# Hybrid state-space block and latent attention with split-precision matmuls

A Trainium2 kernel in Tile, and a series of changes to it. Each change is traced through the code, then its result is given.

The kernel runs a state-space layer (`ssm`) and then a 16-head latent-attention layer (`mla`), and most float32 matmul operands are split into a `hi` and a `lo` float32r part, multiplied in three passes. Weights come through `self.wq`: a request loads and splits later entries into rotating `hi` and `lo` slots, three of each (the pool line of `hi` is among those left out), with ScalarE writing `hi` and VectorE writing `lo`. In `mla`, each head's feed of generators (projections, gate tiles `zt`, output steps) is interleaved by `sched` with timed pieces (`score`, `fetch`, `turn`, `product`), sorted by threshold. `defer` and `tick` postpone work, mostly VectorE's, by a few yields, and inside the inner `manual_schedule` block the engines keep the order of the code. Data dependencies and slot reuse are synchronised by the framework.

## The inputs

The reference program's inputs, by name, type and shape:

~~~text
x: float32 [1, 512, 1024]
norm_w: float32 [2, 1024]
final_norm_w: float32 [1024]
ssm_in_w: float32 [1, 1024, 6176]
ssm_conv_w: float32 [1, 4, 4096]
ssm_conv_b: float32 [1, 4096]
ssm_dt_bias: float32 [1, 32]
ssm_A_log: float32 [1, 32]
ssm_D: float32 [1, 32]
ssm_norm_w: float32 [1, 2048]
ssm_out_w: float32 [1, 2048, 1024]
mla_in_w: float32 [1, 1024, 2752]
mla_q_norm_w: float32 [1, 384]
mla_kv_norm_w: float32 [1, 256]
mla_uq_w: float32 [1, 384, 3072]
mla_ukv_w: float32 [1, 256, 4096]
mla_out_w: float32 [1, 2048, 1024]
fox_in_w: float32 [0, 1024, 8208]
fox_f_bias: float32 [0, 16]
fox_out_w: float32 [0, 2048, 1024]
dil_in_w: float32 [0, 1024, 10240]
dil_out_w: float32 [0, 1024, 1024]
~~~

## The kernel

This version passes the check below. Parts that the changes do not touch are left out, as marked.

~~~python
import functools
import itertools
from contextlib import ExitStack
import numpy as np
import concourse.bass as bass
import concourse.tile as tile
from concourse import mybir
F32 = mybir.dt.float32
F32R = mybir.dt.float32r
AF = mybir.ActivationFunctionType
ALU = mybir.AluOpType
P = 128
T = 512
D = 1024
KD = D // P
NCH = T // P
EPS = 1e-6
NG = 8
NH = 32
MH = 16
QL, KVL = 384, 256
SCALE = 192.0 ** -0.5
C_CW, C_CB, C_NW0, C_NW1, C_FW, C_SNW, C_D, C_QW, C_KW = 0, 128, 160, 168, 176, 184, 200, 216, 219
C_N = 221
K_ID, K_TRIU, K_SLOW, K_ONES, K_MASK, K_COS, K_SIN = 0, 128, 256, 384, 512, 1024, 1536
K_N = 2048
U_IN, U_OUT0, U_M1, U_MZ, U_OUT1 = 0, 48, 64, 70, 86
S0P = (13.82, 14.2, 15.4, 15.6, 17.62)
SU = (0.64, 1.42)
P0 = (6.0, 6.8, 11.91, 15.25, 17.25, 24.88, 34.5)
P1 = (1.0, 2.4, 3.8, 12.0, 18.2)
GN = 16.84
G7 = 33.0
SF = (0.6, 1.0, 2.0, 3.2, 8.0)
SC = (0.0, 0.1, 0.18, 0.28, 0.55)
TU = (0.08, 0.17, 0.47, 0.57)
PR = (0.35, 0.45, 0.74, 0.94)
ZS = 0.8
KO = (4, 4, 4, 8, 10)
MID = 4
NU = 1
LA = (3, 1)
OA = 2
SQ = 2
class Later:
    def __init__(self, fn, lag):
        self.fn, self.lag, self.done = fn, lag, False
    def now(self):
        if not self.done:
            self.done = True
            self.fn()
class SSD:
    def __init__(self, net, g, L, ys):
        self.net, self.nc, self.wk, self.g, self.L, self.ys = net, net.nc, net.wk, g, L, ys
        self.st = net.st.pop(g)
        tri = lambda ap: ap.rearrange("p (c h) -> p c h", c=NCH)
        self.dt, self.dend, self.dtot = tri(net.dt[:]), tri(net.dend), tri(net.dtot)
        self.xw = self.wk.tile([P, 3, 4, 64], F32, tag="xw", name=net.nm("xw"), bufs=1)
        self.xdt = []
    def cb(self):
        nc, net, wk, v = self.nc, self.net, self.wk, self.nc.vector
        B, C = self.st["B"], self.st["C"]
        ch = lambda ap: ap.rearrange("p (c s) -> p c s", c=NCH)
# ... lines 64 to 67 left out
        self.BT = wk.tile([P, 3 * P], F32, tag="BT", name=net.nm("BT"), bufs=1)
        nc.scalar.copy(self.BT[:], pb[:, :3 * P])
        pc = net.ssd_aux()
        for c in range(NCH):
            s = slice(c * P, (c + 1) * P)
            nc.tensor.matmul(pc[:, s], B[:, s], C[:, s], start=True, stop=True)
        cb = wk.tile([P, T], F32, tag="cb", name=net.nm("cb"), bufs=2)
        v.tensor_tensor(ch(cb[:]), ch(pc[:]), net.triu[:, None, :].to_broadcast([P, NCH, P]), op=ALU.mult)
        for L in self.L:
            v.tensor_tensor(L[:], L[:], cb[:], op=ALU.mult)
    def x(self, j):
        nc, net, wk, v = self.nc, self.net, self.wk, self.nc.vector
        x = self.st[f"x{j}"]
        px = net.ssd_aux()
        for c in range(NCH):
# ... lines 83 to 85 left out
        xp = wk.tile([P, NCH, 2, 64], F32, tag="xdt", name=net.nm("xdt"), bufs=2)
# ... lines 87 to 91 left out
    def states(self):
# ... lines 93 to 99 left out
        for c in range(3):
            s = wk.tile([P, 4, 64], F32, tag=f"S{c}", name=net.nm("S"), bufs=1)
# ... lines 102 to 108 left out
    def y(self):
        nc, net, wk, v, g = self.nc, self.net, self.wk, self.nc.vector, self.g
        C = self.st["C"]
        yds, yos, Es = [], [], []
        for j in range(2):
            E = wk.tile([P, T], F32, tag="E", name=net.nm("E"), bufs=2)
# ... lines 115 to 125 left out
        for j in range(2):
            yd = net.ps.tile([P, T], F32, tag="yd", name=net.nm("yd"), bufs=2)
# ... lines 128 to 133 left out
        for j in range(2):
            E, yo, yd = Es[j], yos[j], yds[j]
            y = net.o16.tile([P, T], F32, tag="o", name=net.nm("y"))
            v.tensor_tensor(E[:, P:], yo[:, P:], E[:, P:], op=ALU.mult)
            d = net.cols[:, C_D + 2 * g + j:C_D + 2 * g + j + 1]
            v.scalar_tensor_tensor(y[:], self.st[f"x{j}"][:], d, yd[:], op0=ALU.mult, op1=ALU.add)
            v.tensor_tensor(y[:, P:], y[:, P:], E[:, P:], op=ALU.add)
            v.tensor_tensor(y[:], y[:], self.st[f"z{j}"][:], op=ALU.mult)
            self.ys.append(y)
class Net:
    def __init__(self, ctx, tc, t):
        self.ctx, self.tc, self.nc, self.t = ctx, tc, tc.nc, t
        self.n = 0
    def nm(self, s):
        self.n += 1
        return f"{s}_{self.n}"
    def build(self):
        tc, nc, ctx = self.tc, self.nc, self.ctx
        pool = lambda name, bufs, **k: ctx.enter_context(tc.tile_pool(name=name, bufs=bufs, **k))
# ... lines 153 to 155 left out
        self.wlo = pool("wlo", 3)
        self.act = pool("act", 8)
        self.o16 = pool("o16", 16)
        self.nrm = pool("nrm", 1)
        self.res = pool("res", 8)
# ... lines 161 to 163 left out
        self.cols = const.tile([P, C_N], F32, name="cols")
        self.ident = const.tile([P, P], F32, name="ident")[:]
        self.rows = const.tile([P, 2 * NH], F32, name="rows")
        self.phase, self.group, self.before, self.head = "", [], [], None
        self.wqueue = nc.sync
        self.wq = []
        self.wpos = self.wload = 0
        self.wraws = []
        self.wready = {}
        self.later, self.wlater, self.cuts = [], [], {}
        for g in range(NG):
            for i in range(6):
                self.wq.append(("w", U_IN + 6 * g + i))
        for i in range(16):
            self.wq.append(("w", U_OUT0 + i))
        for i in range(6):
            self.wq.append(("w", U_M1 + i))
        self.wq += [("w", U_MZ + i) for i in range(3)] + [("ua", 0), ("w", U_MZ + 3), ("ub", 0), ("uc", 0), ("w", U_MZ + 4)]
        out = [("w", U_OUT1 + i) for i in range(16)]
        for h in range(14):
            j = h // 2 + 1
            self.wq.append(("ub" if h % 2 else "ua", j))
            self.wq.append(("w", U_MZ + 5 + h) if h < 11 else out.pop(0))
            if h % 2:
                self.wq.append(("uc", j))
        self.wq += out
        with tc.tile_pool(name="ps_s", bufs=1, space=bass.MemoryType.PSUM) as ps, \
                tc.tile_pool(name="ssm", bufs=2) as wk:
            self.ps, self.wk = ps, wk
            self.ssm()
        with tc.tile_pool(name="ps_m", bufs=1, space=bass.MemoryType.PSUM, reuse_waits="tile") as ps, \
                tc.tile_pool(name="mla", bufs=2, reuse_waits="tile") as wk:
            self.ps, self.wk = ps, wk
            with tc.manual_schedule(engines={mybir.EngineType.SP}):
                self.mla()
    lagging = False
    def defer(self, fn, lag=1):
        e = Later(fn, lag)
        if self.lagging:
            self.later.append(e)
        else:
            e.now()
        return e
    def tick(self):
        for e in list(self.later):
            e.lag -= 1
            if e.lag <= 0:
                e.now()
        self.later = [e for e in self.later if not e.done]
    look = 1
    def link(self, ins, others):
        for o in () if self.lagging else others:
            self.tc.add_manual_dep(ins.ins, o.ins.name, mybir.DependencyInfo(
                mybir.DependencyClass.NoSync, mybir.DependencyReason.DATA), reason="table order")
    def table(self):
        if self.phase != "E":
            pre = self.nc.scalar.preload_act_table_set("natural_log_exp_and_others")
            self.link(pre, self.group)
            self.phase, self.group, self.head = "E", [pre], pre
    def E(self, out, in_, func, **k):
        self.table()
        i = self.nc.scalar.activation(out, in_, func, **k)
        self.link(i, [self.head])
        self.group.append(i)
        return i
    def S(self, out, in_, **k):
        if self.phase != "S":
            self.before = self.group
            self.phase, self.group = "S", []
        i = self.nc.scalar.activation(out, in_, AF.Silu, **k)
        self.link(i, self.before)
        self.group.append(i)
        return i
    def sched(self, feed, pieces=()):
        pieces = sorted(pieces, key=lambda p: p[0])
        done = 0.0
        for cost in feed:
            done += cost
            self.tick()
            while pieces and pieces[0][0] <= done:
                pieces.pop(0)[1]()
        for _, fn in pieces:
            fn()
    def weight(self, kind, idx):
        key = (kind, idx)
        self.prefetch(self.wq.index(key) + 1 + self.look)
        w, e = self.wready.pop(key)
        e.now()
        return w
    def prefetch(self, want):
        while self.wlater:
            self.wlater.pop(0).now()
        while self.wload < min(want + 1, len(self.wq)):
            self.wraws.append(self.load_weight(*self.wq[self.wload]))
            self.wload += 1
        while self.wpos < min(want, len(self.wq)):
            w = list(self.split_weight(self.wraws.pop(0)))[-1]
            self.wready[self.wq[self.wpos]] = w, self.wlater[-1]
            self.wpos += 1
    def load_weight(self, kind, idx):
        n = {"w": 1024, "ua": 1024, "ub": 640, "uc": 512}[kind]
        raw = self.wraw.tile([P, n], F32, tag="raw", name=self.nm("raw"))
        self.wqueue.dma_start(raw[:], self.t[kind][idx])
        return raw
    def split_weight(self, raw, cuts=()):
        nc = self.nc
        n = raw.shape[1]
        hi = self.whi.tile([P, n], F32R, tag="hi", name=self.nm("whi"))
        lo = self.wlo.tile([P, n], F32R, tag="lo", name=self.nm("wlo"))
        for a, b in zip((0, *cuts), (*cuts, n)):
            nc.scalar.copy(hi[:, a:b], raw[:, a:b])
            self.wlater.append(self.defer(functools.partial(
                nc.vector.tensor_tensor, lo[:, a:b], raw[:, a:b], hi[:, a:b].bitcast(F32), op=ALU.subtract)))
            yield
        yield hi, lo
    def mm(self, n=T):
        return self.ps.tile([P, n], F32, tag="mm", name=self.nm("mm"), bufs=3)
    def passes(self, w, xh, xl, ks, base=0):
        hi, lo = w
        seq = []
        for k in range(ks):
            c = slice(base + k * P, base + (k + 1) * P)
            seq += [(hi[:, c], xh[k][:]), (hi[:, c], xl[k][:]), (lo[:, c], xh[k][:])]
        return seq
    def gemm(self, ps, w, xh, xl, ks, base=0):
        seq = self.passes(w, xh, xl, ks, base)
        for i, (a, b) in enumerate(seq):
            self.nc.tensor.matmul(ps, a, b, start=i == 0, stop=i == len(seq) - 1)
            if i % 6 == 5 and i < len(seq) - 1:
                yield 6 * 0.216
    def gemm2(self, ps, ws, xh, xl, ks):
        seqs = [self.passes(w, xh, xl, ks) for w in ws]
        for k in range(ks):
            for p, seq in zip(ps, seqs):
                for i in range(3 * k, 3 * k + 3):
                    self.nc.tensor.matmul(p, seq[i][0], seq[i][1], start=i == 0, stop=i == 3 * ks - 1)
            yield 6 * 0.216
    def run(self, g):
        for _ in g:
            self.tick()
    def split(self, src, tagp, pool, n=T, tag=None):
        nc = self.nc
        hi = pool.tile([P, n], F32R, tag=tagp + "h", name=self.nm(tagp + "h"))
        lo = pool.tile([P, n], F32R, tag=tagp + "l", name=self.nm(tagp + "l"))
        nc.scalar.copy(hi[:], src)
        nc.vector.tensor_tensor(lo[:], src, hi[:].bitcast(F32), op=ALU.subtract)
        return hi, lo
    def rstd_of(self, pssum, n, pool=None, tags=("r0", "rt", "rr")):
        nc, pool = self.nc, pool or self.nrm
        r0 = pool.tile([P, T], F32, tag=tags[0], name=self.nm("r0"))
        t = pool.tile([P, T], F32, tag=tags[1], name=self.nm("rt"))
        r = pool.tile([P, T], F32, tag=tags[2], name=self.nm("rr"))
        self.E(r0[:], pssum, AF.Ln, scale=1.0 / n)
        self.E(r0[:], r0[:], AF.Exp, scale=-0.5)
        nc.vector.scalar_tensor_tensor(t[:], pssum, -0.5 / n, r0[:], op0=ALU.mult, op1=ALU.mult)
        nc.vector.tensor_tensor(t[:], t[:], r0[:], op=ALU.mult)
        nc.vector.scalar_tensor_tensor(r[:], t[:], 1.5, r0[:], op0=ALU.add, op1=ALU.mult)
        return r
    def eps_of(self, n):
        nc = self.nc
        if n not in self.epst:
            e = self.const.tile([P, 1], F32, name=f"eps{n}")
            nc.vector.memset(e[:], EPS * n / P)
            self.epst[n] = e
        return self.epst[n][:, 0:1]
    epst = None
    def sumsq(self, tiles, n, pstag, pool=None, tags=("r0", "rt", "rr"), after=None):
        nc = self.nc
        acc = None
        for x in tiles:
            sq = self.nrm.tile([P, T], F32, tag="sq", name=self.nm("sq"), bufs=SQ)
# ... lines 335 to 337 left out
            if acc is None:
                acc = self.nrm.tile([P, T], F32, tag="sqa", name=self.nm("sqa"))
# ... lines 340 to 343 left out
        hi = pool.tile([P, T], F32R, tag=tags[0], name=self.nm("sqh"))
        lo = pool.tile([P, T], F32R, tag=tags[1], name=self.nm("sql"))
        nc.scalar.copy(hi[:], acc[:])
        nc.vector.tensor_tensor(lo[:], acc[:], hi[:].bitcast(F32), op=ALU.subtract)
        ps = self.ps.tile([P, T], F32, tag=pstag, name=self.nm("pssq"), bufs=self.bufs[pstag])
# ... lines 349 to 351 left out
    def ssm(self):
# ... lines 353 to 356 left out
        aux = lambda: self.ps.tile([P, T], F32, tag="aux", name=self.nm("aux"), bufs=3)
        col = lambda i: self.cols[:, i:i + 1]
        nw = self.const.tile([P, KD], F32, name="nw")
# ... lines 360 to 363 left out
        raws = [self.wraw.tile([P, D], F32, tag="raw", name=self.nm("raw")) for _ in range(2)]
        self.wload = 2
        for k in range(KD):
            x = self.res.tile([P, T], F32, tag="res", name=self.nm("x"))
# ... lines 368 to 373 left out
        wdt = wk.tile([P, KD, NH], F32, name="wdt", bufs=1)
        nc.sync.dma_start(wdt[:], t["wdt"])
        nc.sync.dma_start(self.ident, t["con"][:, K_ID:K_ID + P])
        con = wk.tile([P, 3, P], F32, name="con", bufs=1)
# ... lines 378 to 381 left out
        self.onesr = self.const.tile([P, P], F32R, name="onesr")
# ... lines 383 to 385 left out
        for k in range(KD):
            a = self.o16.tile([P, T], F32R, tag="o", name=self.nm("vh"))
            b = self.o16.tile([P, T], F32R, tag="o", name=self.nm("vl"))
# ... lines 389 to 401 left out
        def norm0():
            pss = self.sumsq([x[:] for x in self.xs], D, "aux", after=last)
            box.append(self.rstd_of(pss, D))
# ... lines 405 to 410 left out
        def scaled():
            k = len(uh)
            u = wk.tile([P, T], F32, tag="u", name=self.nm("u"), bufs=3)
            nc.vector.scalar_tensor_tensor(u[:], self.xs[k][:], col(C_NW0 + k), r[:], op0=ALU.mult, op1=ALU.mult)
            a, b = self.split(u[:], "a", self.act)
            uh.append(a)
            ul.append(b)
# ... lines 418 to 443 left out
    def out_half(self, o, half, base, resid):
# ... lines 445 to 450 left out
        def add(m, ps):
            if half == 0:
                r = self.res.tile([P, T], F32, tag="res", name=self.nm("res"))
                nc.sync.dma_start(r[:], resid[m])
                self.part.append(r)
            r = self.part[m]
            nc.vector.tensor_tensor(r[:], ps[:], r[:], op=ALU.add)
# ... lines 458 to 468 left out
    def ssm_dt(self, wdt, aux, vh, vl, r):
        nc, wk, t = self.nc, self.wk, self.t
        w4 = wk.tile([P, KD, 4, NH], F32R, name="w4", bufs=1)
# ... lines 472 to 480 left out
        small = lambda name, n=P, bufs=1: wk.tile([P, n], F32, name=name, tag=name, bufs=bufs)
        d0 = wk.tile([P, T], F32, name="d0", tag="u", bufs=3)
# ... lines 483 to 487 left out
        d1 = wk.tile([P, NCH, 4, NH], F32, name="d1", tag="u", bufs=3)
# ... lines 489 to 513 left out
        a4 = wk.tile([P, NCH, 4, NH], F32, name="a4", tag="u", bufs=3)
# ... lines 515 to 524 left out
        acT = wk.tile([P, T], F32, name="acT", tag="u3", bufs=1)
        eac = wk.tile([P, T], F32, name="eac", tag="u2", bufs=1)
        nc.scalar.copy(acT[:], pa[:])
        self.E(eac[:], acT[:], AF.Exp)
        self.ac_d = self.dram.tile([NH, T], F32, name="ac_d")
        self.ea_d = self.dram.tile([NH, T], F32, name="ea_d")
# ... lines 531 to 546 left out
    def ssm_in(self, g, uh, ul, early):
# ... lines 548 to 550 left out
        for i, (name, ct) in enumerate((("B", 16 + g), ("C", 24 + g), ("x0", 2 * g), ("x1", 2 * g + 1),
# ... lines 552 to 555 left out
            if g == 0 and i in (3, 4):
                ps = self.ps.tile([P, T], F32, tag="yd", name=self.nm("yd"), bufs=2)
# ... lines 558 to 565 left out
            else:
                yield from self.gemm(ps[:], w, xh, xl, KD)
            wait.append(functools.partial(self.ssm_evac, g, i, name, ct, ps, r, out))
            if r is None or r() is not None:
                self.flush()
# ... lines 571 to 573 left out
    def flush(self, n=8):
        while self.wait and n:
            self.wait.pop(0)()
            n -= 1
    def ssm_evac(self, g, i, name, ct, ps, r, out):
        nc, wk = self.nc, self.wk
        col = lambda i: self.cols[:, i:i + 1]
        o = wk.tile([P, T], F32, tag=name, name=self.nm(name), bufs=2)
        out[name] = o
        src = ps
        if r is not None:
            src = o if i >= 4 else wk.tile([P, T], F32, tag="u", name=self.nm("raw"), bufs=3)
# ... lines 586 to 593 left out
    def silus(self, g):
        for n in ("B", "C", "x0", "x1", "z0", "z1"):
            o = self.st[g][n]
            self.S(o[:], o[:])
    def lexp(self, g):
# ... lines 599 to 601 left out
        for h in range(4):
            hh = 4 * g + h
            L = wk.tile([P, T], F32, tag="L", name=self.nm("L"), bufs=4)
# ... lines 605 to 615 left out
    def gnorm(self, g, ys):
        pss = self.sumsq([y[:] for y in ys], 256, "aux")
        r = self.rstd_of(pss, 256)
        for j, y in enumerate(ys):
            self.nc.vector.scalar_tensor_tensor(y[:], y[:], self.cols[:, C_SNW + 2 * g + j:C_SNW + 2 * g + j + 1], r[:],
                                                op0=ALU.mult, op1=ALU.mult)
        return ys
    def bank(self, name):
        return self.ps.tile([P, T], F32, tag="b", name=self.nm(name), bufs=8)
    def mla(self):
# ... lines 626 to 630 left out
        con = wk.tile([P, K_N - K_MASK], F32, name="con2", bufs=1)
        nc.sync.dma_start(con[:], t["con"][:, K_MASK:])
        self.mask, self.cosT, self.sinT = con[:, 0:T], con[:, T:2 * T], con[:, 2 * T:3 * T]
        hd = self.dram.tile([NCH, P, D], F32, name="hd")
        turned = hd[:].rearrange("c (j a) d -> a (c j) d", a=32)
        vh, vl = [], []
        for k in range(KD):
            h = self.h[k]
            a = self.act.tile([P, T], F32R, tag="ah", name=self.nm("vh"))
            b = self.act.tile([P, T], F32R, tag="al", name=self.nm("vl"))
# ... lines 641 to 646 left out
        for i in range(6):
# ... lines 648 to 653 left out
            if i >= 2:
                for k in (2 * i - 4, 2 * i - 3):
                    ht = wk.tile([P, T], F32, tag="ph", name=self.nm("ht"))
# ... lines 657 to 662 left out
            while pend and i >= NU:
                o = self.o16.tile([P, T], F32, tag="o", name=self.nm("cq"))
                v.tensor_tensor(o[:], pend.pop(0)[:], r1[:], op=ALU.mult)
                cq.append(o)
        def swap(raw):
            sw = wk.tile([P, T], F32, tag="rsw", name=self.nm("rsw"), bufs=1)
            for i in range(4):
                j = i ^ 1
                nc.gpsimd.dma_start(sw[32 * i:32 * i + 32, :], raw[32 * j:32 * j + 32, :])
            return sw
        def rope(raw, sw):
            v.tensor_tensor(raw[:], raw[:], self.cosT, op=ALU.mult)
            v.tensor_tensor(sw[:], sw[:], self.sinT, op=ALU.mult)
            v.tensor_tensor(raw[:], raw[:], sw[:], op=ALU.add)
            return raw
        lo, hi = slice(0, 64), slice(64, 128)
        zt = []
        F = [{"w": []} for _ in range(8)]
        def settle(f):
            for e in f["w"]:
                e.now()
            f["w"] = []
        def zgemm(i):
            w = self.weight("w", U_MZ + i)
            ps = self.bank("mm")
            yield from self.gemm(ps[:], w, vh, vl, KD)
            z = self.o16.tile([P, T], F32, tag="o", name=self.nm("z"))
            v.tensor_tensor(z[:], ps[:], r1[:], op=ALU.mult)
            zt.append(z)
            yield 8 * 0.216
        def zsilu(m):
            for i in range(4 * m, 4 * m + 4):
                self.S(zt[i][:], zt[i][:])
            if m:
                self.table()
        def ksplit(src):
            k = wk.tile([P, 2, T], F32R, tag="k", name=self.nm("k"))
            nc.scalar.copy(k[:, 0], src)
            return k, self.defer(functools.partial(
                v.tensor_tensor, k[:, 1], src, k[:, 0].bitcast(F32), op=ALU.subtract))
        def qsplit(src):
            a = wk.tile([P, T], F32R, tag="qh", name=self.nm("qh"))
            b = wk.tile([P, T], F32R, tag="ql", name=self.nm("ql"))
            nc.scalar.copy(a[:], src)
            return (a, b), self.defer(functools.partial(
                v.tensor_tensor, b[:], src, a[:].bitcast(F32), op=ALU.subtract))
        def front_a(j):
            f = F[j]
            w = self.weight("ua", j)
            ps = self.bank("mm")
            yield from self.gemm(ps[:], w, qh, ql, 3)
            raw = wk.tile([P, T], F32, tag="rraw", name=self.nm("rraw"), bufs=1)
            nc.scalar.copy(raw[:], ps[:])
            sw = swap(raw)
            yield 0.2
            ps = self.bank("mm")
            yield from self.gemm(ps[:], w, qh, ql, 3, 384)
            f["q", 0], e = qsplit(ps[:])
            f["w"].append(e)
            yield 0.2
            ps = self.bank("mm")
            yield from self.gemm(ps[:], w, kh, kl, 2, 768)
            f["k", 0], e = ksplit(ps[:])
            f["w"].append(e)
            s1 = wk.tile([P, T], F32R, tag="s1", name=self.nm("s1"), bufs=1)
            s2 = wk.tile([P, T], F32R, tag="s2", name=self.nm("s2"), bufs=2)
            f["r", 0], f["r", 1] = s1, s2
            def casts():
                er.now()
                nc.scalar.copy(s1[lo, :], raw[lo, :])
                nc.scalar.copy(s2[hi, :], raw[hi, :])
            def rests():
                ea.now()
                v.tensor_tensor(s1[hi, :], raw[lo, :], s1[lo, :].bitcast(F32), op=ALU.subtract)
                v.tensor_tensor(s2[lo, :], raw[hi, :], s2[hi, :].bitcast(F32), op=ALU.subtract)
            er = self.defer(functools.partial(rope, raw, sw), 3)
            ea = self.defer(casts, 4)
            f["w"].append(self.defer(rests, 5))
            yield 1.3
        def front_b(j):
            f = F[j]
            w = self.weight("ub", j)
            ps = self.bank("mm")
            yield from self.gemm(ps[:], w, qh, ql, 3)
            f["q", 1], e = qsplit(ps[:])
            f["w"].append(e)
            yield 0.2
            ps = self.bank("mm")
            yield from self.gemm(ps[:], w, kh, kl, 2, 384)
            f["k", 1], e = ksplit(ps[:])
            f["w"].append(e)
            yield 1.3
        def front_v(j):
            f = F[j]
            wh, wl = self.weight("uc", j)
            f["v"] = []
            for half in range(2):
                ps = self.bank("mm")
                for c2 in range(2):
                    c = 2 * half + c2
                    s = slice(c * P, (c + 1) * P)
                    seq = []
                    for k in range(2):
                        wc = slice(k * 256, k * 256 + 256)
                        seq += [(kh[k][:, s], wh[:, wc]), (kh[k][:, s], wl[:, wc]), (kl[k][:, s], wh[:, wc])]
                    for i, (a, b) in enumerate(seq):
                        nc.tensor.matmul(ps[:, c2 * 256:(c2 + 1) * 256], a, b, start=i == 0, stop=i == 5)
                va = wk.tile([P, T], F32R, tag="va", name=self.nm("va"), bufs=3)
                vb = wk.tile([P, T], F32R, tag="vb", name=self.nm("vb"), bufs=3)
                nc.scalar.copy(va[:], ps[:])
                f["w"].append(self.defer(functools.partial(
                    v.tensor_tensor, vb[:], ps[:], va[:].bitcast(F32), op=ALU.subtract)))
                f["v"].append((va, vb))
                yield 1.3
        pd = [self.dram.tile([T, T], F32, name=f"pd{i}") for i in range(2)]
        def score(h, b):
# ... lines 779 to 785 left out
            if b:
                seq = [(qa, kk[:, 0]), (qa, kk[:, 1]), (qb, kk[:, 0]), (r, k1), (r, k2)]
                for k, (x, y) in enumerate(seq):
                    nc.tensor.matmul(ps[:, :n], x[:, s], y[:, :n], start=k == 0, stop=k == 4)
            else:
                both = ps[:, :2 * P].rearrange("p (a t) -> p a t", a=2)
                nc.tensor.matmul(both, qa[:, s], kk[:, :, :P], start=True, stop=False)
                nc.tensor.matmul(ps[:, :P], qb[:, s], kk[:, 0, :P], start=False, stop=False)
                nc.tensor.matmul(both, r[:, s], k12[:, :, :P], start=False, stop=True)
            p = self.res.tile([P, n], F32, tag="res", name=self.nm("p"))
            st = wk.tile([P, 4], F32, tag="st", name=self.nm("st"), bufs=8)
            mask = self.mask[:, T - n:]
            if b == 0:
                v.tensor_tensor(p[:], ps[:, P:2 * P], mask, op=ALU.add)
                mask = p[:]
            v.tensor_tensor_reduce(p[:], ps[:, :n], mask, -SCALE, 3.0e38, ALU.add, ALU.min, st[:, 0:1])
            p_exp = self.defer(functools.partial(
                self.E, p[:], p[:], AF.Exp, scale=-1.0, bias=st[:, 0:1], accum_out=st[:, 1:2]))
            def finish():
                p_exp.now()
                v.reciprocal(st[:, 2:3], st[:, 1:2])
                v.tensor_scalar(p[:], p[:], st[:, 2:3], None, op0=ALU.mult)
                pb = wk.tile([P, T], F32, tag="pb", name=self.nm("pb"))
                v.transpose(pb[:, :n], p[:])
                turned = pd[h % 2][:].rearrange("(j a) q -> a j q", a=32)
                for i in range(4):
                    q = b * P + 32 * i
                    nc.sync.dma_start(turned[:, :n // 32, q:q + 32],
                                      pb[32 * i:32 * i + 32, :n].rearrange("a (j q) -> a j q", q=32))
# ... lines 815 to 818 left out
        def fetch(h):
            while ends:
                ends.pop(0).now()
            for kb in range(NCH):
                n = T - kb * P
                if h % 2:
                    g = ("sqa", "r0", "rt", "sq")[kb]
                    pl = self.nrm.tile([P, T], F32R, tag=g, name=self.nm("pl"), bufs=SQ if g == "sq" else 1)
                else:
                    pl = wk.tile([P, n], F32R, tag=f"pl{kb}", name=self.nm("pl"), bufs=1)
# ... lines 829 to 831 left out
        def turn(h, kb):
            n = T - kb * P
            pl = back[h, kb]
            ph = wk.tile([P, T], F32R, tag="ph", name=self.nm("ph"))
            nc.scalar.copy(ph[:, :n], pl.bitcast(F32))
            e = self.defer(functools.partial(
                v.tensor_tensor, pl, pl.bitcast(F32), ph[:, :n].bitcast(F32), op=ALU.subtract))
            parts[h].append((ph, pl, e))
        def product(h, kb):
            f, i, n = F[h // 2], h % 2, T - kb * P
            if kb == 0:
# ... lines 843 to 848 left out
            s = slice((kb % 2) * 256 + i * P, (kb % 2) * 256 + (i + 1) * P)
            seq = [(va[:, s], ph[:, :n]), (vb[:, s], ph[:, :n]), (va[:, s], pl[:, :n])]
            for k, (x, y) in enumerate(seq):
                nc.tensor.matmul(po[:, kb * P:], x, y, start=kb == 0 and k == 0, stop=kb == NCH - 1 and k == 2)
            if kb == NCH - 1:
                v.tensor_tensor(zt[h][:], po[:], zt[h][:], op=ALU.mult)
        def chain(*gs):
            for g in gs:
                yield from g
        self.hh = []
        def out0():
            yield from self.out_tok(zt, 0, hd)
        def norm(tiles, n, cw):
            at = (wk, ("qh", "ql", "s2"))
            pss = self.sumsq([x[:] for x in tiles], n, "b", *at)
            r = self.rstd_of(pss, n, *at)
            hs, ls = [], []
            for i, x in enumerate(tiles):
                v.scalar_tensor_tensor(x[:], x[:], col(cw + i), r[:], op0=ALU.mult, op1=ALU.mult)
                a = wk.tile([P, T], F32R, tag="ch", name=self.nm("ch"), bufs=5)
                b = wk.tile([P, T], F32R, tag="cl", name=self.nm("cl"), bufs=5)
                nc.scalar.copy(a[:], x[:])
                v.tensor_tensor(b[:], x[:], a[:].bitcast(F32), op=ALU.subtract)
                hs.append(a)
                ls.append(b)
            return hs, ls
        def steps(h):
            return [functools.partial(score, h, b) for b in range(NCH)] + [functools.partial(fetch, h)]
        outg = out0()
        self.run(zgemm(0))
        qh, ql = norm(cq[:3], QL, C_QW)
        self.run(zgemm(1))
        kh, kl = norm(cq[3:5], KVL, C_KW)
        self.run(zgemm(2))
        kr = rope(cq[5], swap(cq[5]))
        k12 = wk.tile([P, 2, T], F32R, name="k12", bufs=1)
        k1, k2 = k12[:, 0], k12[:, 1]
        lo, hi = slice(0, 64), slice(64, 128)
        nc.scalar.copy(k1[lo, :], kr[lo, :])
        nc.scalar.copy(k2[hi, :], kr[hi, :])
        v.tensor_tensor(k2[lo, :], kr[lo, :], k1[lo, :].bitcast(F32), op=ALU.subtract)
        v.tensor_tensor(k1[hi, :], kr[hi, :], k2[hi, :].bitcast(F32), op=ALU.subtract)
        fa = front_a(0)
        self.run(itertools.islice(fa, 4))
        self.run(zgemm(3))
        zsilu(0)
        self.run(fa)
        E = mybir.EngineType
        with self.tc.manual_schedule(engines={E.SP, E.DVE, E.Activation, E.Pool}):
            self.lagging, self.look = True, 2
            self.sched(chain(front_b(0), front_v(0), zgemm(4)), list(zip(SF, steps(0))))
            for h in range(MH):
                feed, cost = [], 0.0
                j = h // 2 + 1
                if h < 14:
                    feed.append(front_a(j) if h % 2 == 0 else front_b(j))
                    cost += 5.2 if h % 2 == 0 else 5.9
                if h < 11:
                    feed.append(zgemm(5 + h))
                    cost += 5.2
                if h >= 11:
                    k = KO[h - 11]
                    feed.append(itertools.islice(outg, k))
                    cost += 1.3 * k
                if h % 2 and h < 14:
                    feed.append(front_v(j))
                at = SC if h + 1 < MH else ()
                pieces = [(x * cost, fn) for x, fn in zip(at, steps(h + 1))]
                pieces += [(x * cost, functools.partial(turn, h, b)) for b, x in enumerate(TU)]
                pieces += [(x * cost, functools.partial(product, h, b)) for b, x in enumerate(PR)]
                if h < 13 and h % 4 == 3:
                    pieces.append((ZS * cost, functools.partial(zsilu, h // 4 + 1)))
                if h == 10:
                    pieces.append((0.8 * cost, functools.partial(self.cut, zt, 0, 4)))
                self.sched(chain(*feed), pieces)
            self.run(outg)
            self.run(self.out_tok(zt, 1, None))
    def cut(self, o, half, n):
        done = self.cuts.setdefault(half, [])
        while len(done) < min(n, 8):
            src = o[8 * half + len(done)][:]
            a = self.act.tile([P, T], F32R, tag="ah", name=self.nm("ah"))
            b = self.act.tile([P, T], F32R, tag="al", name=self.nm("al"))
            self.nc.scalar.copy(a[:], src)
            done.append((a, b, self.defer(functools.partial(
                self.nc.vector.tensor_tensor, b[:], src, a[:].bitcast(F32), op=ALU.subtract))))
    def out_tok(self, o, half, hd):
        nc, wk, v, t = self.nc, self.wk, self.nc.vector, self.t
        self.cut(o, half, OA)
        hl = self.cuts[half]
        if half:
            self.fw = [wk.tile([P, T], F32, tag=g, name=self.nm("fw"), bufs=1) for g in ("rraw", "rsw")]
            for n in range(2):
                nc.sync.dma_start(self.fw[n][:], t["fw"][:, n * T:(n + 1) * T])
            ss = [wk.tile([P, 16], F32, name=f"ss{c}", bufs=1) for c in range(NCH)]
            ed = wk.tile([P, 1], F32, name="epsd", bufs=1)
            v.memset(ed[:], EPS)
        def step(ps, c, w, n, ks, start, stop, a=0, b=T):
            hi, lo = w
            s = slice(c * P, (c + 1) * P)
            seq = []
            for q, k in enumerate(ks):
                m = slice(q * T + a, q * T + b)
                x, y, e = hl[k]
                e.now()
                seq += [(x[:, s], hi[:, m]), (y[:, s], hi[:, m]), (x[:, s], lo[:, m])]
            for i, (x, y) in enumerate(seq):
                nc.tensor.matmul(ps[:, a:b], x, y, start=start and i == 0, stop=stop and i == 5)
        def done(ps, c, n, a=0, b=T):
            r = self.hh[c][n]
            v.tensor_tensor(r[:, a:b], ps[:, a:b], r[:, a:b], op=ALU.add)
            if half == 0:
                return
            st = ss[c]
            sq = self.nrm.tile([P, T], F32, tag="sq", name=self.nm("sqt"), bufs=SQ)
            m = 2 * n + (a > 0)
            nc.scalar.activation(sq[:, a:b], r[:, a:b], AF.Square, scale=D ** -0.5, accum_out=st[:, m:m + 1])
            if n == 0:
                v.tensor_tensor(st[:, 1:2], st[:, 0:1], ed[:], op=ALU.add)
            elif b < T:
                v.tensor_tensor(st[:, 1:2], st[:, 1:2], st[:, m:m + 1], op=ALU.add)
            else:
                x, sm = st[:, m:m + 1], st[:, 1:2]
                self.E(st[:, 4:5], x, AF.Ln, bias=sm)
                self.E(st[:, 5:6], st[:, 4:5], AF.Exp, scale=-0.5)
                v.tensor_scalar(st[:, 6:7], x, sm, -0.5, op0=ALU.add, op1=ALU.mult)
            v.tensor_tensor(r[:, a:b], r[:, a:b], self.fw[n][:, a:b], op=ALU.mult)
            if n == 1 and b == T:
                v.scalar_tensor_tensor(st[:, 7:8], st[:, 5:6], st[:, 6:7], st[:, 5:6], op0=ALU.mult, op1=ALU.mult)
                v.scalar_tensor_tensor(st[:, 8:9], st[:, 7:8], 1.5, st[:, 5:6], op0=ALU.add, op1=ALU.mult)
                r0, r1 = self.hh[c]
                nc.scalar.activation(r0[:], r0[:], AF.Copy, scale=st[:, 8:9])
                nc.sync.dma_start(t["out"][c, :, 0:T], r0[:])
                v.tensor_scalar(r1[:], r1[:], st[:, 8:9], None, op0=ALU.mult)
                nc.scalar.dma_start(t["out"][c, :, T:D], r1[:])
        for n in range(2):
            last = half == 1 and n == 1
            cuts = [(c, 0, T) for c in range(NCH)]
            if last:
                cuts[-1:] = [(NCH - 1, 0, T // 2), (NCH - 1, T // 2, T)]
            ps = [self.bank("ot") for _ in cuts]
            base = U_OUT1 + 8 * half + 4 * n
            for u in range(2 if last else 4):
                w = self.weight("w", base + u)
                self.cut(o, half, 2 * u + 2 + OA)
                if half == 0 and n == 0 and u == 2:
                    for _, _, e in hl:
                        e.now()
                    for c in range(NCH):
                        r = [self.o16.tile([P, T], F32, tag="o", name=self.nm("hr")) for _ in range(2)]
                        for m in range(2):
                            nc.sync.dma_start(r[m][:], hd[c, :, m * T:(m + 1) * T])
                        self.hh.append(r)
                for q, (c, a, b) in zip(ps, cuts):
                    step(q, c, w, n, (2 * u, 2 * u + 1), u == 0, u == 3, a, b)
                    if b == T:
                        yield 1.3
                    if u == 3:
                        done(q, c, n)
                if half == 0 and n == 1:
                    self.cut(o, 1, 2 * u + 2)
            if last:
                w2, w3 = self.weight("w", base + 2), self.weight("w", base + 3)
                for q, (c, a, b) in zip(ps, cuts):
                    step(q, c, w2, n, (4, 5), False, False, a, b)
                    step(q, c, w3, n, (6, 7), False, True, a, b)
                    done(q, c, n, a, b)
                    yield 2.6
def hybrid_ssd_mla_kernel(tc, t):
    with ExitStack() as ctx, tc.manual_schedule(engines={mybir.EngineType.PE}):
        Net(ctx, tc, t).build()
def _constants():
# ... lines 1021 to 1029 left out
    con[:, K_COS:K_COS + T] = np.tile(np.cos(ang), (4, 1))
# ... lines 1031 to 1033 left out
def _layout(x, norm_w, final_norm_w, ssm_in_w, ssm_conv_w, ssm_conv_b, ssm_dt_bias, ssm_A_log, ssm_D,
            ssm_norm_w, ssm_out_w, mla_in_w, mla_q_norm_w, mla_kv_norm_w, mla_uq_w, mla_ukv_w, mla_out_w, **_):
    def tiles(w):
        k, n = w.shape
        return w.reshape(k // P, P, n // P, P).transpose(2, 1, 0, 3).reshape(n // P, P, k)
# ... lines 1039 to 1044 left out
    mi = np.asarray(mla_in_w)[0]
    rope = mi[:, 640:704]
    m1 = tiles(np.concatenate([mi[:, :640], rope, rope], 1))
    mz = tiles(mi[:, 704:])
    mo = np.asarray(mla_out_w)[0].reshape(2, 4, 2, P, 2, 512).transpose(0, 4, 1, 3, 2, 5).reshape(16, P, 1024)
# ... lines 1050 to 1054 left out
    kn = lambda i: flat(ukv[:, :, 0, i])
    ua = np.concatenate([flat(uq[..., 128:].transpose(0, 1, 3, 2, 4)), qn(0), kn(0)], 2)
    ub = np.concatenate([qn(1), kn(1)], 2)
    uc = flat(ukv[:, :, 1].transpose(0, 1, 3, 2, 4))
# ... lines 1059 to 1070 left out
def kernel(**inputs):
# ... lines 1072 to 1076 left out
    for name, arr in a.items():
        t[name] = nc.dram_tensor(f"in_{name}_dram", arr.shape, F32, kind="ExternalInput").ap()
    t["out"] = nc.dram_tensor("out_0_dram", (NCH, P, D), F32, kind="ExternalOutput").ap()
# ... lines 1080 to 1084 left out
~~~

## The check

Each version is built for the chip and then run in the instruction-level simulator with its race detector on. The run must end, and the outputs must be finite and agree with the reference within bounds. A version can fail by a data race (a PSUM bank conflict among them), a semaphore race, a deadlock, NaN or inf, wrong values, a read of memory that it has not written, or a refusal by the build. The simulator fills memory that was never written with NaN and refuses most reads of bytes that still belong to an earlier tile. Tile gives a tile its slot at its first write; tiles of one tag take their slots in the order in which the code first writes them, while other ready work may be reordered; a deadlock over slots is found when the kernel is built.

## Change 1, to the kernel above

~~~diff
--- before.py
+++ after.py
@@ -33,9 +33,10 @@
 G7 = 33.0
 SF = (0.6, 1.0, 2.0, 3.2, 8.0)
 SC = (0.0, 0.1, 0.18, 0.28, 0.55)
-TU = (0.08, 0.17, 0.47, 0.57)
-PR = (0.35, 0.45, 0.74, 0.94)
-ZS = 0.8
+TU = (0.12, 0.22, 0.46, 0.66)
+PR = (0.28, 0.4, 0.66, 0.94)
+VB = 4.4
+ZS = 0.44
 KO = (4, 4, 4, 8, 10)
 MID = 4
 NU = 1
@@ -182,10 +183,10 @@
         out = [("w", U_OUT1 + i) for i in range(16)]
         for h in range(14):
             j = h // 2 + 1
-            self.wq.append(("ub" if h % 2 else "ua", j))
-            self.wq.append(("w", U_MZ + 5 + h) if h < 11 else out.pop(0))
-            if h % 2:
-                self.wq.append(("uc", j))
+            self.wq += [("ua", j)] if h % 2 == 0 else [("ub", j), ("uc", j)]
+            if h < 11:
+                self.wq.append(("w", U_MZ + 5 + h))
+            self.wq += [out.pop(0) for _ in range({11: 1, 12: 1, 13: 2}.get(h, 0))]
         self.wq += out
         with tc.tile_pool(name="ps_s", bufs=1, space=bass.MemoryType.PSUM) as ps, \
                 tc.tile_pool(name="ssm", bufs=2) as wk:
@@ -724,20 +725,19 @@
             yield from self.gemm(ps[:], w, kh, kl, 2, 768)
             f["k", 0], e = ksplit(ps[:])
             f["w"].append(e)
+            rot = rope(raw, sw)
             s1 = wk.tile([P, T], F32R, tag="s1", name=self.nm("s1"), bufs=1)
             s2 = wk.tile([P, T], F32R, tag="s2", name=self.nm("s2"), bufs=2)
             f["r", 0], f["r", 1] = s1, s2
             def casts():
-                er.now()
-                nc.scalar.copy(s1[lo, :], raw[lo, :])
-                nc.scalar.copy(s2[hi, :], raw[hi, :])
+                nc.scalar.copy(s1[lo, :], rot[lo, :])
+                nc.scalar.copy(s2[hi, :], rot[hi, :])
             def rests():
                 ea.now()
-                v.tensor_tensor(s1[hi, :], raw[lo, :], s1[lo, :].bitcast(F32), op=ALU.subtract)
-                v.tensor_tensor(s2[lo, :], raw[hi, :], s2[hi, :].bitcast(F32), op=ALU.subtract)
-            er = self.defer(functools.partial(rope, raw, sw), 3)
-            ea = self.defer(casts, 4)
-            f["w"].append(self.defer(rests, 5))
+                v.tensor_tensor(s1[hi, :], rot[lo, :], s1[lo, :].bitcast(F32), op=ALU.subtract)
+                v.tensor_tensor(s2[lo, :], rot[hi, :], s2[hi, :].bitcast(F32), op=ALU.subtract)
+            ea = self.defer(casts, 1)
+            f["w"].append(self.defer(rests, 2))
             yield 1.3
         def front_b(j):
             f = F[j]
@@ -752,8 +752,6 @@
             f["k", 1], e = ksplit(ps[:])
             f["w"].append(e)
             yield 1.3
-        def front_v(j):
-            f = F[j]
             wh, wl = self.weight("uc", j)
             f["v"] = []
             for half in range(2):
@@ -896,7 +894,7 @@
         E = mybir.EngineType
         with self.tc.manual_schedule(engines={E.SP, E.DVE, E.Activation, E.Pool}):
             self.lagging, self.look = True, 2
-            self.sched(chain(front_b(0), front_v(0), zgemm(4)), list(zip(SF, steps(0))))
+            self.sched(chain(front_b(0), zgemm(4)), list(zip(SF, steps(0))))
             for h in range(MH):
                 feed, cost = [], 0.0
                 j = h // 2 + 1
@@ -910,14 +908,15 @@
                     k = KO[h - 11]
                     feed.append(itertools.islice(outg, k))
                     cost += 1.3 * k
-                if h % 2 and h < 14:
-                    feed.append(front_v(j))
                 at = SC if h + 1 < MH else ()
                 pieces = [(x * cost, fn) for x, fn in zip(at, steps(h + 1))]
                 pieces += [(x * cost, functools.partial(turn, h, b)) for b, x in enumerate(TU)]
-                pieces += [(x * cost, functools.partial(product, h, b)) for b, x in enumerate(PR)]
-                if h < 13 and h % 4 == 3:
-                    pieces.append((ZS * cost, functools.partial(zsilu, h // 4 + 1)))
+                at = [x * cost for x in PR]
+                if h % 2 and h < 14:
+                    at[1] = min(at[1], VB)
+                pieces += [(x, functools.partial(product, h, b)) for b, x in enumerate(at)]
+                if h and h % 4 == 0:
+                    pieces.append((ZS * cost, functools.partial(zsilu, h // 4)))
                 if h == 10:
                     pieces.append((0.8 * cost, functools.partial(self.cut, zt, 0, 4)))
                 self.sched(chain(*feed), pieces)
~~~

The change merges `front_v` into `front_b`, calls `rope` directly in `front_a`, reorders `self.wq` to match, and moves the turns, products and `zsilu`. Two things are to be checked: whether the second `va`/`vb` pair can get its slots given where `product(h, 1)` is issued, and whether each `zsilu` falls after its `zgemm` writes and before the final `product` of each of its heads.

`va` and `vb` have three slots each, and head h = 2j − 1 still reads both pairs of `F[j - 1]` while `front_b(j)` writes two more. The second new pair needs the old first pair, read last by `product(h, 1)`. The yields of `front_b` sum to 1.296, 1.496, 2.796, 4.096 and 5.396, so the threshold min(4.44, 4.4) issues that product just after the pair's copy. ScalarE waits at the copy. The product's `ph` copy was issued at 2.796 (0.22 · 11.1 = 2.442) and its `pl` subtraction by the tick at 4.096. On TensorE `score(h + 1, 3)`, `product(h, 0)` and the second half's twelve matmuls lie between, and none of them waits for that copy, so the slots come free.

`zsilu(h // 4)` in heads 4, 8 and 12 reads `zt[h]` to `zt[h + 3]`. `zgemm(5 + h)` wrote the last of them in head h − 2. Pieces are sorted, so 0.44 · cost precedes `product(h, 3)` at 0.94 · cost, and the other three tiles are multiplied in later heads. Both places hold. The queue's `ub`, `uc`, `w` order equals the request order, and four steps per head finish an output weight before the next request.

Verdict: it passes the check.

Result: the version passed the check.

## Change 2, on top of change 1

~~~diff
--- before.py
+++ after.py
@@ -37,7 +37,7 @@
 PR = (0.28, 0.4, 0.66, 0.94)
 VB = 4.4
 ZS = 0.44
-KO = (4, 4, 4, 8, 10)
+KO = (3, 4, 5, 8, 10)
 MID = 4
 NU = 1
 LA = (3, 1)
~~~

The change sets `KO` to `(3, 4, 5, 8, 10)`, so heads 11 and 13 advance `outg` by three and five steps instead of four. Two things are to be checked: whether `cut` reads each `zt` tile only after its last `product`, and whether `hi` and `lo` slots of a weight `outg` still holds between heads are freed without needing work queued behind later `split_weight` writes.

Head 10 cuts `zt[0]` to `zt[3]`; `out_tok` cuts `zt[4]` and `zt[5]` at u = 1 in head 12 and `zt[6]` and `zt[7]` at u = 2 in head 13, long after `product(7, 3)`. Heads 11 to 14 take 20 steps, so `zt[8]` to `zt[13]` are cut in head 15 and the last two after the loop. The first place holds.

Three steps in head 11 leave weight `U_OUT1` owing its c = 3 matmuls. Head 12 then requests `ua` 7, which splits `ub` 7. The three `hi` slots (three `lo`, `pool("wlo", 3)`) hold `U_OUT1`, `ua` 7 and `U_OUT1 + 1`, so the `hi` copy stops ScalarE, and the tick at 1.296 puts its `lo` subtraction on VectorE, which stops too.

TensorE goes on: two `mm` banks await ScalarE, three `score` banks (thresholds 0, 1.04, 1.872) await VectorE, and three `ot` banks are open, eight in all. `score(13, 3)`, issued at 2.992, needs a ninth. The last gemm of `ua` 7 and the c = 3 step stand behind it, so no `hi` slot is freed: a deadlock.

Verdict: it deadlocks.

Result: the version deadlocked.

~~~text
DeadlockException: Deadlock detected!
Tile whi_1433_7065 (needed by I-7067, InstTensorCopy from kernel.py::275) is waiting for a slot of tag 'hi' of pool 'whi' (bufs=3); all of that tag's slots are held by whi_1384_6858, whi_1409_6954, whi_1429_7030.
Tile s_1454_7151 (needed by I-7152, InstMatmult from kernel.py::787) is waiting for a slot of tag 'b' of pool 'ps_m' (bufs=8); all of that tag's slots are held by mm_1435_7068, mm_1445_7108, ot_1424_7024, ot_1425_7025, ot_1426_7026, s_1436_7076, s_1439_7084, s_1448_7131.
If the tiles on a line above must be live at the same time, raise bufs= for their tag or give some of them another tag.
  line 1079, in kernel: with tile.TileContext(nc) as tc:
~~~

## Change 3, to the kernel above

~~~diff
--- before.py
+++ after.py
@@ -33,10 +33,10 @@
 G7 = 33.0
 SF = (0.6, 1.0, 2.0, 3.2, 8.0)
 SC = (0.0, 0.1, 0.18, 0.28, 0.55)
-TU = (0.08, 0.17, 0.47, 0.57)
-PR = (0.35, 0.45, 0.74, 0.94)
-ZS = 0.8
-KO = (4, 4, 4, 8, 10)
+TU = (0.2, 0.36, 0.52, 0.7)
+PR = (0.4, 0.56, 0.72, 0.94)
+ZS = 0.44
+KO = (3, 4, 5, 8, 10)
 MID = 4
 NU = 1
 LA = (3, 1)
~~~

The change retimes the schedule through `TU`, `PR`, `ZS` and `KO`, leaving the weight queue and the order of the feeds untouched. Two things are to be checked: whether the weight `outg` holds across an `islice` boundary leaves enough `hi` and `lo` slots for the weights split meanwhile, and whether each `turn` finds a free `ph` slot given where the earlier `product` calls are issued.

The queue here runs `ub` 6, `U_OUT1`, `uc` 6, `ua` 7, `U_OUT1 + 1`, `ub` 7, and head 11 now takes three of the four steps on `U_OUT1`. `front_v(6)` requests `uc` 6 and splits `U_OUT1 + 1`, which gets the slot of `uc` 6 after its matmuls. In head 12 `self.weight("ua", j)` splits `ub` 7 while `U_OUT1`, `ua` 7 and `U_OUT1 + 1` fill the three `hi` slots. That copy stops ScalarE; its `lo` subtraction, issued by the tick at 1.296, stops VectorE.

TensorE then fills two `mm` banks for ScalarE and three banks of `score(13, 0)` to `score(13, 2)` for VectorE, beside three `ot` banks. `score(13, 3)` (0.28 · 10.4 = 2.912) needs a ninth of eight `b` banks. The third gemm of `ua` 7 and the c = 3 step of `U_OUT1` come later on TensorE, so neither frees a slot and the circle is closed.

The two `ph` slots suffice: `product(h, 0)` at 0.4 precedes `turn(h, 2)` at 0.52, and `product(h, 1)` at 0.56 precedes `turn(h, 3)` at 0.7.

Verdict: it deadlocks.

Result: the version deadlocked.

~~~text
DeadlockException: Deadlock detected!
Tile whi_1433_7070 (needed by I-7072, InstTensorCopy from kernel.py::274) is waiting for a slot of tag 'hi' of pool 'whi' (bufs=3); all of that tag's slots are held by whi_1364_6773, whi_1411_6951, whi_1423_7020.
Tile s_1453_7153 (needed by I-7154, InstMatmult from kernel.py::789) is waiting for a slot of tag 'b' of pool 'ps_m' (bufs=8); all of that tag's slots are held by mm_1435_7073, mm_1444_7110, ot_1406_6945, ot_1407_6946, ot_1408_6947, s_1436_7081, s_1439_7089, s_1447_7133.
If the tiles on a line above must be live at the same time, raise bufs= for their tag or give some of them another tag.
  line 1080, in kernel: with tile.TileContext(nc) as tc:
~~~

## Change 4, on top of change 1

~~~diff
--- before.py
+++ after.py
@@ -911,12 +911,9 @@
                 at = SC if h + 1 < MH else ()
                 pieces = [(x * cost, fn) for x, fn in zip(at, steps(h + 1))]
                 pieces += [(x * cost, functools.partial(turn, h, b)) for b, x in enumerate(TU)]
-                at = [x * cost for x in PR]
-                if h % 2 and h < 14:
-                    at[1] = min(at[1], VB)
-                pieces += [(x, functools.partial(product, h, b)) for b, x in enumerate(at)]
-                if h and h % 4 == 0:
-                    pieces.append((ZS * cost, functools.partial(zsilu, h // 4)))
+                pieces += [(x * cost, functools.partial(product, h, b)) for b, x in enumerate(PR)]
+                if h < 13 and h % 4 == 3:
+                    pieces.append((ZS * cost, functools.partial(zsilu, h // 4 + 1)))
                 if h == 10:
                     pieces.append((0.8 * cost, functools.partial(self.cut, zt, 0, 4)))
                 self.sched(chain(*feed), pieces)
~~~

The change drops the `VB` cap on `product(h, 1)` and issues `zsilu(h // 4 + 1)` on heads with `h % 4 == 3`. Two things are to be checked: whether the second `va`/`vb` pair in `front_b` can get slots still read by `product(h, 1)`, and whether all four `zt` tiles of each `zsilu` are written by `zgemm` before it reads them.

On odd heads below 14 the cost is 11.1 (5.9 + 5.2, or 5.9 + 1.3 · 4), which puts `product(h, 1)` at 0.4 · 11.1 = 4.44. `front_b` reaches 4.096 after its first `va`/`vb` pair and 5.396 after its second, so the product is issued after the second pair's copy, which must wait for a slot that this product reads last. Nothing it needs lies behind that copy: `turn(h, 1)` at 2.442 was issued at 2.796, and its `pl` subtraction by the tick at 4.096. At 5.396 it sorts first, ahead of `zsilu` at 4.884 and `turn(h, 2)` at 5.106. TensorE has `score(h + 1, 3)`, `product(h, 0)` and the second half's twelve matmuls in front of it, none of which waits for that copy, so the product runs and the slots are freed.

`zsilu(h // 4 + 1)` runs in heads 3, 7 and 11 on `zt[h + 1]` to `zt[h + 4]`. `zgemm(5 + h)` runs in head h, so the last of these, `zt[7]`, `zt[11]` and `zt[15]`, were appended and written in heads 2, 6 and 10. The framework orders each Silu after that VectorE write, and the earliest final product on these tiles is in head h + 1.

Verdict: it passes the check.

Result: the version passed the check.

## Change 5, on top of change 4

~~~diff
--- before.py
+++ after.py
@@ -33,11 +33,10 @@
 G7 = 33.0
 SF = (0.6, 1.0, 2.0, 3.2, 8.0)
 SC = (0.0, 0.1, 0.18, 0.28, 0.55)
-TU = (0.12, 0.22, 0.46, 0.66)
-PR = (0.28, 0.4, 0.66, 0.94)
-VB = 4.4
+TU = (0.2, 0.36, 0.52, 0.7)
+PR = (0.4, 0.56, 0.72, 0.94)
 ZS = 0.44
-KO = (4, 4, 4, 8, 10)
+KO = (3, 4, 5, 8, 10)
 MID = 4
 NU = 1
 LA = (3, 1)
@@ -912,8 +911,8 @@
                 pieces = [(x * cost, fn) for x, fn in zip(at, steps(h + 1))]
                 pieces += [(x * cost, functools.partial(turn, h, b)) for b, x in enumerate(TU)]
                 pieces += [(x * cost, functools.partial(product, h, b)) for b, x in enumerate(PR)]
-                if h < 13 and h % 4 == 3:
-                    pieces.append((ZS * cost, functools.partial(zsilu, h // 4 + 1)))
+                if h and h % 4 == 0:
+                    pieces.append((ZS * cost, functools.partial(zsilu, h // 4)))
                 if h == 10:
                     pieces.append((0.8 * cost, functools.partial(self.cut, zt, 0, 4)))
                 self.sched(chain(*feed), pieces)
~~~

The change sets new `TU`, `PR` and `KO` values, removes `VB`, and issues `zsilu(h // 4)` on nonzero heads divisible by four. Two things are to be checked: whether the second `va`/`vb` pair in `front_b` can get slots that `product(h, 1)` must first release, and whether weights `outg` holds between heads free their `hi` and `lo` slots before later `split_weight` writes must have them.

`product(h, 1)` now has the threshold 0.56 · 11.1 = 6.216 on odd heads below 11, so it is issued at 6.692, after six matmuls of `zgemm`, while the second `va` copy already holds ScalarE at about 5.396. It needs `turn(h, 1)`, issued at 4.096, and its `pl` subtraction, which the tick at 5.396 issues ahead of the pair's own `vb`. The `zgemm` weight was split when `ub` was requested. TensorE therefore reaches the product, and the slots come free.

`KO[0]` = 3 leaves `U_OUT1` without its c = 3 step when head 12 requests `ua` 7. That request splits `ub` 7, but the three `hi` slots hold `U_OUT1`, `ua` 7 and `U_OUT1 + 1`. ScalarE stops at the copy, and VectorE stops at the `lo` subtraction issued by the tick at 1.296.

Two `mm`, three `ot` and the banks of `score(13, 0)` to `score(13, 2)` make eight, none of which can drain. `score(13, 3)`, issued at 2.992, needs another. On TensorE it precedes the last gemm of `ua` 7 and the c = 3 step, the matmuls that would free a `hi` slot: a deadlock.

Verdict: it deadlocks.

Result: the version deadlocked.

~~~text
DeadlockException: Deadlock detected!
Tile whi_1433_7065 (needed by I-7067, InstTensorCopy from kernel.py::274) is waiting for a slot of tag 'hi' of pool 'whi' (bufs=3); all of that tag's slots are held by whi_1384_6858, whi_1407_6947, whi_1429_7027.
Tile s_1453_7148 (needed by I-7149, InstMatmult from kernel.py::786) is waiting for a slot of tag 'b' of pool 'ps_m' (bufs=8); all of that tag's slots are held by mm_1435_7068, mm_1444_7105, ot_1424_7021, ot_1425_7022, ot_1426_7023, s_1436_7076, s_1439_7084, s_1447_7128.
If the tiles on a line above must be live at the same time, raise bufs= for their tag or give some of them another tag.
  line 1075, in kernel: with tile.TileContext(nc) as tc:
~~~

## Change 6, to the kernel above

~~~diff
--- before.py
+++ after.py
@@ -182,10 +182,10 @@
         out = [("w", U_OUT1 + i) for i in range(16)]
         for h in range(14):
             j = h // 2 + 1
-            self.wq.append(("ub" if h % 2 else "ua", j))
-            self.wq.append(("w", U_MZ + 5 + h) if h < 11 else out.pop(0))
-            if h % 2:
-                self.wq.append(("uc", j))
+            self.wq += [("ua", j)] if h % 2 == 0 else [("ub", j), ("uc", j)]
+            if h < 11:
+                self.wq.append(("w", U_MZ + 5 + h))
+            self.wq += [out.pop(0) for _ in range({11: 1, 12: 1, 13: 2}.get(h, 0))]
         self.wq += out
         with tc.tile_pool(name="ps_s", bufs=1, space=bass.MemoryType.PSUM) as ps, \
                 tc.tile_pool(name="ssm", bufs=2) as wk:
~~~

The change reorders `self.wq` so that `uc` directly follows `ub` and the output weights are spread over heads 11 to 13; the feeds keep their order. Two things are to be checked: whether every key that `weight` requests is still queued exactly once, and whether `hi` and `lo` have slots for each prefetched weight while `uc` waits for `front_v`.

The loop queues `ua`, `ub` and `uc` 1 to 7, `U_MZ + 5` to `U_MZ + 15` and four of sixteen output weights; `self.wq += out` adds the other twelve. Each key stands once.

Head 13 still requests `ub` 7, `U_OUT1 + 2`, `uc` 7, but `uc` 7 is now queued second. With `look` = 2 the request for `U_OUT1 + 2` splits two weights. `U_OUT1 + 3` takes the slot of `ub` 7; `uc` 7 and `U_OUT1 + 2` hold the others, so the `hi` copy of `U_OUT1 + 4` stops ScalarE. The `cut` copies of `zt[6]` and `zt[7]` queue behind it, `for _, _, e in hl:` puts their subtractions on VectorE, which stops, and the seventh `hr` load waits for the "o" slot of `zt[6]`.

`turn(13, 1)` ran at 2.796, so the tick at 4.096 issued its `pl` subtraction behind those. `product(13, 1)`, issued at 5.396, needs it, and TensorE stops. Steps c = 2 and c = 3 and `front_v(7)`, which would free a `hi` slot, stand behind: ScalarE waits for TensorE, TensorE for VectorE, VectorE for ScalarE.

Verdict: it deadlocks.

Result: the version deadlocked.

~~~text
DeadlockException: Deadlock detected!
Tile raw_1499_7354 (needed by I-7355, InstDMACopy from kernel.py::266) is waiting for a slot of tag 'raw' of pool 'wraw' (bufs=2); all of that tag's slots are held by raw_1477_7273, raw_1498_7352.
Tile whi_1502_7359 (needed by I-7361, InstTensorCopy from kernel.py::274) is waiting for a slot of tag 'hi' of pool 'whi' (bufs=3); all of that tag's slots are held by whi_1464_7198, whi_1478_7275, whi_1500_7356.
Tile hr_1514_7382 (needed by I-7384, InstDMACopy from kernel.py::1000) is waiting for a slot of tag 'o' of pool 'o16' (bufs=16); all of that tag's slots are held by hr_1508_7370, hr_1509_7371, hr_1510_7374, hr_1511_7375, hr_1512_7378, hr_1513_7379, z_1014_5218, z_1055_5390, z_1104_5625, z_1145_5797, z_1194_6027, z_1235_6199, z_1284_6434, z_1325_6606, z_1374_6836, z_965_4988.
[cut]
~~~
